# A change to a kernel

A Trainium2 kernel in raw Bass. Each change is traced through the code before it is run; then its result is given, and at the end why.

## The inputs

From the reference program:

~~~python
D_MODEL = 1024
BATCH = 1
SEQ = 1024
DEPTH = 1
DEC_BATCH = 8
DEC_SEQ = 16
PAST_LEN = 256
CHUNK = 64
HGRN_BLOCK = CHUNK // 4
A_HEADS = 4
A_DK = 128
A_DV = 128
A_WIDTH = A_HEADS * A_DV
B_WIDTH = D_MODEL // 2
CONV_W = 3
D_FF = 2816
N_IN = 4 * A_WIDTH + 3 * B_WIDTH
EPS = 1e-6
kernel_name = 'hybrid_hgrn2_shortconv_convffn_stream_step'
_drawn_inputs = setup_inputs
def setup_inputs(seed: int = 0) -> dict:
    key = jax.random.key(seed)
    ks = jax.random.split(key, 32)
    D = D_MODEL
    def nrm(k, shape, scale):
        return jax.random.normal(k, shape, jnp.float32) * scale
    return {
        'x_prompt': nrm(ks[0], (BATCH, SEQ, D), 1.0),
        'x_sample': nrm(ks[1], (DEC_BATCH, DEC_SEQ, D), 1.0),
        'state_hgrn': nrm(ks[2], (DEPTH, DEC_BATCH, A_HEADS, A_DK, A_DV), 0.5),
        'state_conv': nrm(ks[3], (DEPTH, DEC_BATCH, CONV_W - 1, B_WIDTH), 1.0),
        'state_ffn_conv': nrm(ks[4], (DEPTH, DEC_BATCH, CONV_W - 1, D_FF), 1.0),
        'c_prompt': nrm(ks[5], (BATCH, D), 1.0),
        'c_sample': nrm(ks[6], (DEC_BATCH, D), 1.0),
        'w_ada': nrm(ks[7], (DEPTH, D, 6 * D), 0.5 * D ** -0.5),
        'b_ada': nrm(ks[8], (DEPTH, 6 * D), 0.02),
        'g_pre_mix': 1.0 + nrm(ks[9], (DEPTH, D), 0.05),
        'g_post_mix': 1.0 + nrm(ks[10], (DEPTH, D), 0.05),
        'g_pre_ffn': 1.0 + nrm(ks[11], (DEPTH, D), 0.05),
        'g_post_ffn': 1.0 + nrm(ks[12], (DEPTH, D), 0.05),
        'w_in': nrm(ks[13], (DEPTH, D, N_IN), D ** -0.5),
        'hgrn_lb_logits': nrm(ks[14], (DEPTH, A_WIDTH), 1.0),
        'hgrn_norm': 1.0 + nrm(ks[15], (DEPTH, A_DV), 0.05),
        'w_pa': nrm(ks[16], (DEPTH, A_WIDTH, D), A_WIDTH ** -0.5),
        'conv_w': nrm(ks[17], (DEPTH, CONV_W, B_WIDTH), CONV_W ** -0.5),
        'w_pb': nrm(ks[18], (DEPTH, B_WIDTH, D), B_WIDTH ** -0.5),
        'w_bgate': nrm(ks[19], (DEPTH, D, 2 * D), D ** -0.5),
        'w_o': nrm(ks[20], (DEPTH, D, D), D ** -0.5),
        'w_up': nrm(ks[21], (DEPTH, D, 2 * D_FF), D ** -0.5),
        'ffn_conv_w': nrm(ks[22], (DEPTH, CONV_W, D_FF), CONV_W ** -0.5),
        'w_down': nrm(ks[23], (DEPTH, D_FF, D), D_FF ** -0.5),
    }
def setup_inputs(seed=0):
    import zlib
    import numpy as np
    out = dict(_drawn_inputs(seed))
    spreads = {}
    factors = {'state_hgrn': 8.0, 'g_post_mix': 3.64, 'g_post_ffn': 4.1, 'hgrn_norm': 5.395}
    for name, (base, spread) in spreads.items():
        noise = np.random.default_rng([zlib.crc32(name.encode()), seed]).standard_normal(out[name].shape)
        drawn = base * np.exp(spread * noise) if base else spread * noise
        out[name] = __import__('jax').numpy.asarray(drawn.astype(out[name].dtype))
    for name, factor in factors.items():
        out[name] = (out[name] * factor).astype(out[name].dtype)
    return out
~~~

## The kernel

This version passes the check below. Parts that the changes do not touch are left out, as marked.

~~~python
from contextlib import ExitStack
import concourse.bass as bass
from concourse import mybir
P = 128
F32 = mybir.dt.float32
F32R = mybir.dt.float32r
U32 = mybir.dt.uint32
ALU = mybir.AluOpType
ACT = mybir.ActivationFunctionType
NEG_HUGE = -3.0e38
LN_FLOOR = 2.0 ** -63
EPS = 1e-6
class Link:
    def __init__(self, eng, sem, base=0):
        self.eng, self.sem, self.base, self.n = eng, sem, base, 0
# ... lines 16 to 19 left out
def build_trunk(nc, io):
    NP_, D = io["x_prompt"].shape[1:]
# ... lines 22 to 25 left out
    H = AW // P
    T = NP_ + NB * LS
    KD = D // P
# ... lines 29 to 31 left out
    NPT = NP_ // P
    NG, G = 3, T // 3
    C = NB + 1
    HALF = D // 2
# ... lines 36 to 39 left out
    gate_scratch = nc.dram_tensor("gate_rows_scratch", (2, C, D), F32, kind="Internal").ap()
    kfv_scratch = nc.dram_tensor("k_logf_v_scratch", (3, P, H, T), F32, kind="Internal").ap()
    x1_scratch = nc.dram_tensor("x_after_mixer_scratch", (T, D), F32, kind="Internal").ap()
    top = ExitStack()
    sems, kept, parts = {}, {}, [1]
    def sem(name):
        if name.startswith(("ws_", "late_")):
            if name not in kept:
                kept[name] = nc.alloc_semaphore(name)
            return kept[name]
        if name not in sems:
            sems[name] = nc.alloc_semaphore(f"{name}_part{parts[0]}")
        return sems[name]
# ... lines 53 to 57 left out
    def hold(sp, name, value):
        sp.wait_ge(sem(name), value)
        sp.sem_inc(sem("sp_passed"), 1)
    def sb(ctx, name, shape, dt=F32, side="left"):
        return ctx.enter_context(nc.sbuf_tensor(name, shape, dt, side=side))
    def pb(ctx, name, shape):
        return ctx.enter_context(nc.psum_tensor(name, shape, F32))
    def f32(ap):
        return ap.bitcast(F32)
    PASSES = ((0, 0), (0, 1), (1, 0))
    SLOTS = 2
    def give_slots(eng, names):
        for name in names:
            eng.sem_inc(sem(name), SLOTS)
    def pairs(eng, count, body):
        with eng.Fori(0, count // 2, 1) as i:
            for s in range(2):
                body(i, s)
    def start_at_one(eng, names):
        for name in names:
            eng.sem_inc(sem(name), 1)
    class WeightStream:
        def __init__(self, name, raw, halves):
            self.name, self.raw, self.halves = name, raw, halves
        def start(self, eng):
            eng.sem_inc(sem(self.name + "_lo"), SLOTS)
            eng.sem_inc(sem(self.name + "_mm"), SLOTS * NG)
        def load(self, sp, u, s, src, raw=None):
            k = src.shape[0] // P
            if raw is None:
                raw = self.raw[:, s, 0:k * P].rearrange("p (k m) -> p k m", m=P)
            hold(sp, self.name + "_lo", u * 2 + (s + 1))
            sp.dma_start(raw, src.rearrange("(k p) m -> p k m", p=P)).then_inc(sem(f"{self.name}_in{s}"), 16)
        def split(self, pool, u, s, k, raw=None):
            if raw is None:
                raw = self.raw[:, s, :k * P].rearrange("p (k m) -> p k m", m=P)
# ... lines 94 to 96 left out
            pool.tensor_tensor(hi, raw, ones[:, 0:1].unsqueeze(1).to_broadcast([P, k, P]), ALU.mult) \
                .then_inc(sem(self.name + "_hi"), 1)
            pool.wait_ge(sem(self.name + "_hi"), u * 2 + (s + 1))
            pool.tensor_tensor(lo, raw, f32(hi), ALU.subtract).then_inc(sem(self.name + "_lo"), 1)
        def high(self, act, u, s, k):
            raw, hi = self.raw[:, s, :k * P], self.halves[:, s, 0, :k * P]
            act.wait_ge(sem(f"{self.name}_in{s}"), u * 16 + 16)
            act.wait_ge(sem(self.name + "_mm"), u * (2 * NG) + (s + 1) * NG)
            act.activation(hi, raw, ACT.Copy).then_inc(sem(self.name + "_hi"), 1)
        def low(self, pool, u, s, k):
            pool.wait_ge(sem(self.name + "_hi"), u * 2 + (s + 1))
            pool.tensor_tensor(self.halves[:, s, 1, :k * P], self.raw[:, s, :k * P], f32(self.halves[:, s, 0, :k * P]),
                               ALU.subtract).then_inc(sem(self.name + "_lo"), 1)
        def product(self, pe, u, s, k, moving, bank, between=None):
            pe.wait_ge(sem(self.name + "_lo"), u * 2 + (s + 3))
            for g in range(NG):
                out, free, value = bank(g)
                pe.wait_ge(sem(free), value)
                for j, (a, b) in enumerate(PASSES):
# ... lines 116 to 129 left out
    with top:
# ... lines 131 to 142 left out
        before_h = ExitStack()
        wada_first = sb(before_h, "w_ada_first", [P, KD, 2 * D])
        before_h.close()
        h = sb(top, "h", [P, 2, KD, T], F32R)
        Q = sb(top, "q", [P, H, T], side="right")
        M = sb(top, "middle", [P, KD, T])
# ... lines 149 to 165 left out
        def halves_of_h(pool, name, u, s, full):
# ... lines 167 to 173 left out
            pool.tensor_tensor(h[:, 1, :, tok], buf, f32(h[:, 0, :, tok]), ALU.subtract).then_inc(sem(name + "_lo"), 1)
# ... lines 175 to 210 left out
        mixer = ExitStack()
# ... lines 212 to 216 left out
        ROUND = 2 * D
        SLICES = 4
        ada = sb(mixer, "ada_rest", [P, 4, C * KD])
        ctx = ExitStack()
        with ctx:
# ... lines 222 to 224 left out
            arow = sb(ctx, "ada_rows", [P, HALF])
            tiny = sb(ctx, "lb_steps", [P, 8, H])
            assert NPT == 2 * SLICES and ROUND == 2 * D
            xt = [wada[:, t // 2, t % 2 * D:(t % 2 + 1) * D] for t in range(NPT)] + [Q[:, 3, 0:D]]
            junk = sb(ctx, "squares", [P, D])
# ... lines 230 to 232 left out
            first_psum = ExitStack()
            pT = pb(first_psum, "p_xT", [P, 2, 2, 512])
            pcol = pb(first_psum, "p_cols", [P, 2, 512])
            first_psum.close()
# ... lines 237 to 240 left out
            ft = [M[:, n, :] for n in range(4)]
            kst, lst, vst = (M[:, 4 + n, :] for n in range(3))
            AFTER = (2, 2, 2, 1, 1, 0)
            assert sum(AFTER) == KD and H == 4 and ROUND == 4 * HALF
# ... lines 245 to 247 left out
            def low_part(eng, g, k, name):
# ... lines 249 to 251 left out
                eng.tensor_tensor(h[:, 1, k, piece(g)], M[:, k, piece(g)], f32(h[:, 0, k, piece(g)]), ALU.subtract) \
# ... lines 253 to 257 left out
            def qfi_sync(sp):
# ... lines 259 to 261 left out
                sp.sem_inc(sem("ada_done"), SLICES)
# ... lines 263 to 306 left out
            def qfi_gpsimd(pool):
# ... lines 308 to 321 left out
                with pool.Fori(0, 2, 1) as i:
                    for n in range(2, 8):
                        ws.split(pool, i * 3 + n // 2, n % 2, KD)
            def qfi_scalar(act):
# ... lines 326 to 333 left out
                for t in range(NT):
                    act.wait_ge(sem(f"x_in{t}"), 16)
                    link(act.activation(junk[:, :], xt[t], ACT.Square, accum_out=stat[:, t, 0:1]))
                    link(act.activation(stat[:, t, 1:2], stat[:, t, 0:1], ACT.Ln, scale=1.0 / D, bias=eps[:, :]))
# ... lines 338 to 344 left out
                for g in range(NG):
                    for k in range(KD):
                        tok = slice(g * G, min((g + 1) * G, NP_))
                        act.activation(h[:, 0, k, tok], M[:, k, tok], ACT.Identity, scale=scale1[:, k, 0:1],
                                       bias=shift1[:, k, 0:1]).then_inc(sem("h_hi"), 1)
                    if g == 1:
                        act.wait_ge(sem("h_sample"), 2)
                        act.activation(h[:, 0, :, NP_:], M[:, :, NP_:], ACT.Copy).then_inc(sem("h_sample_hi"), 1)
                for g in range(NG):
                    for k in range(KD // 2):
                        act.wait_ge(sem("h_hi"), g * KD + k + 1)
                        prompt = M[:, k, g * G:min((g + 1) * G, NP_)]
# ... lines 357 to 359 left out
                for i in range(2):
                    for n in range(2):
                        u, s, hd = i * 3, n, i * 2 + n
                        ws.arrived(act, u, s)
                        act.activation(by_group(Q[:, hd, :]), groups(ps[s]), ACT.Silu).then_inc(sem(f"qfi_pfree{s}"), 1)
# ... lines 365 to 387 left out
                    for n in range(2):
# ... lines 389 to 392 left out
                        act.activation(by_group(vst[:, :]), groups(ps[s]), ACT.Copy).then_inc(sem(f"qfi_pfree{s}"), 1)
# ... lines 394 to 397 left out
            def qfi_vector(dve):
                def keep_tile(t):
                    dve.wait_ge(sem("in_xT"), t + 1)
                    dve.tensor_copy(M[:, :, t * P:(t + 1) * P], pT[:, t % 2].rearrange("p a (k t) -> p (a k) t", t=P)) \
# ... lines 402 to 414 left out
                for n, r in enumerate(stack_rows):
# ... lines 416 to 420 left out
                dve.tensor_tensor(tiny[:, 0], lg, lg, ALU.subtract).then_inc(sem("lb_shifted"), 1)
# ... lines 422 to 424 left out
                link(dve.tensor_tensor(tiny[:, 4], tiny[:, 3], tiny[:, 3], ALU.subtract))
# ... lines 426 to 444 left out
                def modulated_samples():
                    sample = M[:, :, NP_:].rearrange("p k (b l) -> p k b l", l=LS)
                    for n, (op, par) in enumerate(((ALU.mult, scale1), (ALU.add, shift1))):
# ... lines 448 to 450 left out
                for g in range(NG):
                    for k in range(KD // 2, KD):
                        dve.wait_ge(sem("h_hi"), g * KD + k + 1)
                        prompt = M[:, k, g * G:min((g + 1) * G, NP_)]
# ... lines 455 to 461 left out
                for hd in range(H):
# ... lines 463 to 467 left out
                    link(dve.scalar_tensor_tensor(step[0], z, 0.0, step[1], ALU.min, ALU.subtract))
# ... lines 469 to 472 left out
                    dve.sem_inc(sem(f"qfi_pfree{s}"), 1)
# ... lines 474 to 487 left out
            def qfi_tensor(pe):
                def ada_slice(k, w):
                    for j in range(4):
                        last = pe.matmul(pada[32 * j:32 * j + 32, :], cs[:, k, :], w[:, j * HALF:(j + 1) * HALF],
# ... lines 492 to 512 left out
                for k in range(KD):
# ... lines 514 to 518 left out
                    if k == 5:
                        pe.wait_ge(sem("rows_in"), 16 * N_ROWS_IN)
                        for n, r in enumerate(stack_rows):
# ... lines 522 to 568 left out
        rec = ExitStack()
# ... lines 570 to 602 left out
        def chunk_act(act, x, u, s, levels, at_level):
# ... lines 604 to 606 left out
            for l in range(levels):
# ... lines 608 to 617 left out
                if l == 1:
                    act.wait_ge(sem(x + "vT"), c + 1)
                    act.activation(vt[:, :], pt[:, :], ACT.Copy).then_inc(sem(x + "vt"), 1)
# ... lines 621 to 625 left out
            act.activation(kdt[:, :], pt[:, :], ACT.Copy).then_inc(sem(x + "kdt"), 1)
# ... lines 627 to 633 left out
        def chunk_dve(dve, x, u, s, tok, levels, state_update, at_level):
            c = u * 2 + s
            L2, T1 = 2 * levels, levels + 1
            R_, K_, Q_ = R[:, s, :], Kc[:, s, :], Q[:, :, tok]
# ... lines 638 to 641 left out
            def take_diagonal():
                dve.wait_ge(sem(x + "diag"), c + 1)
                dve.wait_ge(sem(x + "taken"), c * T1 + 1)
                dve.sem_inc(sem("dve_passed"), 1)
                dve.copy_predicated(heads(A[:, :]), ident[:, :].bitcast(U32).unsqueeze(1).to_broadcast([P, H, P]),
                                    heads(px[:, :])).then_inc(sem(x + "taken"), 1)
            def take(l):
                dve.wait_ge(sem(x + "lev"), c * levels + (l + 1))
                dve.wait_ge(sem(x + "taken"), c * T1 + (l + 2))
                dve.sem_inc(sem("dve_passed"), 1)
# ... lines 652 to 657 left out
            for l in range(levels):
# ... lines 659 to 661 left out
                half = lambda ap: ap.rearrange("p (n t) -> p n t", t=hh)
# ... lines 663 to 673 left out
                dve.tensor_tensor(blocks(Kl[:, l % 2, :], l)[:, :, 0, :], half(El[:, l % 2, :]), k[:, :, 0, :],
# ... lines 675 to 689 left out
                .then_inc(sem(x + "on"), 1)
        def chunk_step(pe, x, u, s, tok, levels, step, inter, state_product):
# ... lines 692 to 699 left out
            elif step == "diagonal":
                chunk_in(pe, x, u, s)
                pe.wait_ge(sem(x + "lnms"), c + 1)
                for hd in range(H):
                    last = pe.matmul(head(px, hd), head(Kc[:, s, :], hd), Q[:, hd, tok], start=True, stop=True)
# ... lines 705 to 717 left out
                    pe.wait_ge(sem(x + "on"), c + 1)
# ... lines 719 to 739 left out
        TM, SG = M[:, 0:KB, :], M[:, KB:KB + H, :]
        U0 = N_QFI // 2
        FIRST_COL = (4 * AW + BW, 4 * AW + 2 * BW, 4 * AW)
        S0 = [M[:, b // 2, b % 2 * HW:(b % 2 + 1) * HW] for b in range(NB)]
# ... lines 744 to 769 left out
        def level_masks(pool):
# ... lines 771 to 786 left out
            pool.sem_inc(sem("masks_ready"), 1)
# ... lines 788 to 793 left out
        def g_scalar(act):
            def g_out(m):
                hd, g = m // NG, m % NG
                ws.arrived(act, U0 + hd // 2, hd % 2, g)
                act.activation(SG[:, hd, g * G:(g + 1) * G], ring[:, g, 0:G], ACT.Copy) \
# ... lines 799 to 805 left out
        def g_vector(dve):
            def states():
# ... lines 808 to 824 left out
                dve.sem_inc(sem("s_state"), H)
# ... lines 826 to 831 left out
            dve.sem_inc(sem("gates_ready"), 1)
# ... lines 833 to 903 left out
        def tile_source(q):
            j, n = divmod(q, 3)
            if q == TILES:
                return w_bgate[:, D:D + P]
# ... lines 908 to 927 left out
        def ring_sync(sp):
            def load_prompt_chunk(c):
# ... lines 930 to 934 left out
                for dst, src in ((RL[:, s, 0, :], kfv_scratch[1, :, :, tok]), (KQ[:, s, 0, :], kfv_scratch[0, :, :, tok]),
                                 (KQ[:, s, 1, :], Q[:, :, tok]), (Vc[:, s, :], kfv_scratch[2, :, :, tok])):
# ... lines 937 to 970 left out
        def ring_scalar(act):
# ... lines 972 to 985 left out
            def v_out(c):
# ... lines 987 to 990 left out
                act.activation(vt[:, :], pt[:, :], ACT.Copy).then_inc(sem("p_vt"), 1)
            def kd_out(c):
# ... lines 993 to 995 left out
                act.activation(kdt[:, :], pt[:, :], ACT.Copy).then_inc(sem("p_kdt"), 1)
# ... lines 997 to 1004 left out
            def c_out(j, g):
                ws.arrived(act, *slot(3 * j), g)
                act.activation(y[:, g * G:(g + 1) * G], ring[:, g, 0:G], ACT.Copy).then_inc(sem(f"ring{g}"), 1)
# ... lines 1008 to 1046 left out
        def ring_vector(dve):
# ... lines 1048 to 1061 left out
            def take_diagonal(c):
# ... lines 1063 to 1066 left out
                dve.sem_inc(sem("dve_passed"), 1)
                dve.copy_predicated(heads(A[:, :]), ident[:, :].bitcast(U32).unsqueeze(1).to_broadcast([P, H, P]),
                                    heads(po[:, :])).then_inc(sem("p_taken"), 1)
            def take(c, l):
# ... lines 1071 to 1076 left out
                dve.sem_inc(sem("dve_passed"), 1)
# ... lines 1078 to 1095 left out
            def normed(c):
                dve.wait_ge(sem("p_rs"), c + 1)
                dve.scalar_tensor_tensor(Q[:, :, tokens(c)], heads(po[:, :]), a_norm, heads(Kd[:, :]), ALU.mult, ALU.mult) \
# ... lines 1099 to 1191 left out
        def ring_tensor(pe):
# ... lines 1193 to 1260 left out
                    return
                pe.wait_ge(sem("p_sq"), c + 1)
                pe.wait_ge(sem("p_state"), (c + 1) * H)
                pe.matmul(px[:, :], ones[:, :], Qb[:, :], start=True, stop=True).then_inc(sem("p_ms"), 1)
            def steps_at(done):
                for c in range(CHUNKS):
                    for run, (step, which) in zip(RUNS[c], in_order(c)):
                        if run == done:
                            level(which, step) if isinstance(step, int) else step(which)
            for q in range(TILES):
                ws.product(pe, *slot(q), KD, h, lambda g: (ring[:, g, :], f"ring{g}", H + q),
# ... lines 1272 to 1277 stand in the diff
        sg = sb(mix_bufs, "gate_sigmoid", [P, T])
        gated = sb(mix_bufs, "gated", [P, T])
        U_MIX = (N_QFI + 4 * KB) // 2
        HALVES = ((D, io["w_pb"][0], U_MIX), (0, io["w_pa"][0], U_MIX + KD))
        def mix_sync(sp):
            def turn(n, j):
                col, w_proj, u0 = HALVES[n]
                ws.load(sp, j + u0, 0, w_bgate[:, bass.ds(j * P + col, P)])
                ws.load(sp, j + u0, 1, w_proj[:, bass.ds(j * P, P)])
            with sp.Fori(1, KD, 1) as j:
                turn(0, j)
            turn(1, 0)
            turn(1, 1)
            sp.wait_ge(sem("branch_hi"), 2 * H)
            sp.wait_ge(sem("branch_lo"), 2 * H)
            for k in range(H):
# ... lines 1294 to 1303 stand in the diff
                    local = j + n * KD
                    ws.product(pe, j + u0, 0, KD, h, two_slots(pmix, "mix", local, 0))
                    if isinstance(j, int):
                        pe.wait_ge(sem("branch_lo"), (n + 1) * H)
                    ws.product(pe, j + u0, 1, H, branch, two_slots(pmix, "mix", local, 1))
                turn(0)
                with pe.Fori(1, KD, 1) as j:
                    turn(j)
        def mix_scalar(act):
            act.wait_ge(sem("p_state"), H * CHUNKS)
            for k in range(H):
                for g in range(NG):
                    act.wait_ge(sem(f"ring{g}"), H + 3 * k + 3)
                act.activation(branch[:, 0, k, :], TM[:, k, :], ACT.Copy).then_inc(sem("branch_hi"), 1)
            act.activation(SG, SG, ACT.Silu).then_inc(sem("silu_g"), 1)
            for n, (_, _, u0) in enumerate(HALVES):
                if n == 1:
                    ws.arrived(act, u0 - 1, 1)
# ... lines 1322 to 1331 stand in the diff
                dve.wait_ge(sem("branch_hi"), k + 1)
                dve.tensor_tensor(branch[:, 1, k, :], TM[:, k, :], f32(branch[:, 0, k, :]), ALU.subtract) \
                    .then_inc(sem("branch_lo"), 1)
            dve.wait_ge(sem("branch_lo"), H)
            for n, (_, _, u0) in enumerate(HALVES):
                if n == 1:
                    for k in range(H):
                        dve.wait_ge(sem("branch_hi"), H + k + 1)
                        dve.tensor_tensor(branch[:, 1, k, :], Q[:, k, :], f32(branch[:, 0, k, :]), ALU.subtract) \
                            .then_inc(sem("branch_lo"), 1)
                def first_half(j):
                    ws.arrived(dve, j + u0, 1)
                    dve.wait_ge(sem("mix_pfree0"), j + 2)
                    dve.tensor_tensor(M[:, bass.ds(j, 1), :].rearrange("p a (g t) -> p (a g) t", t=G), by_group(sg[:, :]),
                                      groups(pmix[1]), ALU.mult).then_inc(sem("mix_pfree1"), 1)
                def second_half(j):
                    z = M[:, bass.ds(j, 1), :]
                    dve.wait_ge(sem("mix_pfree0"), j + (KD + 2))
                    dve.wait_ge(sem("mix_z"), j + 1)
                    for g in range(NG):
                        part = slice(g * G, (g + 1) * G)
                        ws.arrived(dve, j + u0, 1, g)
                        dve.tensor_tensor(gated[:, part], sg[:, part], pmix[1][:, g, 0:G], ALU.mult) \
                            .then_inc(sem("mix_pfree1" if g == NG - 1 else "mix_gated"), 1)
                        if g == NG - 1:
                            dve.wait_ge(sem("mix_pfree1"), j + (KD + 2))
# ... lines 1358 to 1363 stand in the diff
                        first_half(j)
                        if j == 0:
                            dve.wait_ge(sem("silu_g"), 1)
                        dve.tensor_tensor(Q[:, j, :], Q[:, j, :], SG[:, j, :], ALU.mult).then_inc(sem("readout_gated"), 1)
                    dve.wait_ge(sem("readout_gated"), H)
# ... lines 1369 to 1376 stand in the diff
                start_at_one(sp, ["mix_pfree0", "mix_pfree1", "mix_z"])
                start_at_one(sp, ["s_" + n for n in CHUNK_STARTS])
                qfi_sync(sp)
                g_sync(sp)
                ring_sync(sp)
                mix_sync(sp)
            @block.gpsimd
            def _(pool):
                qfi_gpsimd(pool)
                g_gpsimd(pool)
                ring_gpsimd(pool)
                mix_gpsimd(pool)
# ... lines 1389 to 1406 left out
        mix_bufs.close()
        mixer.close()
# ... lines 1409 to 1412 left out
        def load_gate(sp, dst, n, sample, sem_name):
            if sample:
                for b in range(NB):
                    sp.dma_start(dst[b * LS:(b + 1) * LS, :], gate_scratch[n, b + 1:b + 2, :].to_broadcast([LS, D])) \
                        .then_inc(sem(sem_name), 16)
            else:
                sp.dma_start(dst, gate_scratch[n, 0:1, :].to_broadcast([P, D])).then_inc(sem(sem_name), 16)
        x_rows, x_sample_rows = token_rows("x_prompt", "x_sample")
        out_sum = M[:, :, :].rearrange("p k t -> p (k t)").rearrange("p (t a n) -> p t a n", a=2, n=HALF)
        def out_tile(t):
            return M[:, :, :].rearrange("p k t -> p (k t)")[:, t * D:(t + 1) * D]
        y_rows, y_sample_rows = token_rows("y_prompt", "y_sample")
# ... lines 1425 to 1432 stand in the diff
        ff = sb(late, "mlp_hidden", [P, 2, 2, T], F32R, "right")
        U = sb(late, "gate_in", [P, 2 + NP_], side="right")
        y = sb(late, "gate_conv", [P, T], side="right")
        mid_psum = ExitStack()
        pm = pb(mid_psum, "p_m", [P, 2, 2, 512])
        pT = pb(mid_psum, "p_x1T", [P, 2, 2, 512])
        mid_psum.close()
        ctx = ExitStack()
        with ctx:
            wup = WeightStream("wup", wup_raw, sb(ctx, "wup_halves", [P, 2, 2, KD * P], F32R))
            mid_only = ExitStack()
            X = sb(mid_only, "x_tile_mid", [P, 2, D])
            ps = [pb(ctx, f"p_up{s}", [P, NG, 512]) for s in range(2)]
            pdn = pb(ctx, "p_down", [P, 2, 512])
            raw = [Q[:, 0, 0:D], Q[:, 1, 0:D], Q[:, 2, 0:D], Q[:, 3, 0:D], X[:, 0, :], X[:, 1, :], Q[:, 0, 0:D], Q[:, 1, 0:D]]
            full, mix_gate = Q[:, 0:1, 0:D], Q[:, 2, 0:D]
            xn = (Q[:, 1, 0:D], Q[:, 3, 0:D])
            mid_stat = sb(mid_only, "stat_mid", [P, 8])
            mid_only.close()
# ... lines 1452 to 1459 stand in the diff
                return pT[:, 1 - s]
            def last_full(t):
                return (xn[1] if t == NPT - 1 else full[:, 0, :]).rearrange("p (k t) -> p k t", t=P)
            room = Q[:, :, :].rearrange("p h t -> p (h t)")
            gate = [room[:, n * D:(n + 1) * D] for n in range(2)]
            small = room[:, 4 * D:]
            Us = small[:, 0:NB * (2 + LS)].rearrange("p (b t) -> p b t", t=2 + LS)
            fw, stat = small[:, 160:163], small[:, 192:192 + NT * 5].rearrange("p (t n) -> p t n", n=5)
            Xo = [room[:, 2 * D:3 * D], room[:, 3 * D:4 * D], wd_raw[:, 0], wd_raw[:, 1], wup.raw[:, 0], wup.raw[:, 1]]
            assert NB * (2 + LS) <= 160 and 192 + NT * 5 <= 4 * (T - D)
            TURNS, DOWNS = KF // 2, NT * 2
            fcw = cols[:, o_fcw:o_fcw + 3 * KF].rearrange("p (w f) -> p w f", f=KF)
# ... lines 1472 to 1481 left out
                       (new_conv[:, n_s:], io["conv_prompt"].rearrange("a b w (k p) -> (a b w k) p", p=P))]
            def history_psum(n):
                return ps[n // 4][0:HISTORY[n][0].shape[1], 2, (n % 4) * P:(n % 4 + 1) * P]
            last_sums = (pdn, ps[0][:, 0:2, :], ps[1][:, 0:2, :])
            AHEAD = len(last_sums)
            with nc.Block() as block:
                @block.sync
                def _(sp):
                    give_slots(sp, ["mid_xT", "mid_pT", "mid_lo"])
                    wup.start(sp)
                    start_at_one(sp, ["m_mm", "mid_xn", "x1_out0", "x1_out1"])
# ... lines 1493 to 1501 stand in the diff
                    sp.wait_ge(sem("wo_lo"), KD)
                    def load_x(u, s, src, normed):
                        if normed is not None:
                            hold(sp, "mid_xn", normed + 1)
                        hold(sp, f"x1_out{s}", u * 16 + 1)
                        sp.dma_start(X[:, s, :], src).then_inc(sem(f"x_mid_in{s}"), 16)
                    def store(u, s, dst):
                        hold(sp, "x1", u * 2 + s + 1)
                        sp.dma_start(dst, X[:, s, :]).then_inc(sem(f"x1_out{s}"), 16)
                    load_x(0, 0, x_rows(0), None)
                    sp.wait_ge(sem("z_hi"), 2)
                    sp.wait_ge(sem("z_lo"), 2)
                    wup.load(sp, 0, 0, w_gate[:, 0:P], first_raw[0])
                    wup.load(sp, 0, 1, w_val[:, 0:P], first_raw[1])
                    with sp.Fori(0, NPT // 2 - 1, 1) as i:
# ... lines 1517 to 1537 left out
                    with sp.Fori(0, TURNS - 1, 1) as g:
# ... lines 1539 to 1555 left out
                    for n, (src, dst) in enumerate(HISTORY):
# ... lines 1557 to 1559 left out
                        sp.wait_ge(sem("y"), t + 1)
                        sp.dma_start(y_rows(t) if t < NPT else y_sample_rows, Xo[t % len(Xo)]).then_inc(sem(f"y_out{t}"), 16)
                        if t >= 2 and t - 2 + len(Xo) < NT:
                            sp.wait_ge(sem(f"y_out{t - 2}"), 16)
                            load_x1(t - 2 + len(Xo))
                    sp.wait_ge(sem("history_out"), 16 * len(HISTORY))
                    for t in range(NT):
                        sp.wait_ge(sem(f"y_out{t}"), 16)
                @block.gpsimd
                def _(pool):
                    def z_lo(t, s):
                        pool.wait_ge(sem("z_hi"), t + 1)
# ... lines 1572 to 1578 stand in the diff
                    z_lo(3, 1)
                    wup.split(pool, 0, 1, KD, first_raw[1])
                    with pool.Fori(0, 2, 1) as i:
                        for s in range(2):
                            z_lo(i * 2 + s + 4, s)
                            halves_of_h(pool, "mid", i, s, full)
                    z_lo(NPT, 0)
                    for t in range(4, NPT - 2):
                        halves_of_h(pool, "mid", t // 2, t % 2, full)
                    def up_tiles(u, f):
                        wup.low(pool, u + f, 0, KD)
                        wup.low(pool, u + f, 1, KD)
                    def down_tile(g):
# ... lines 1592 to 1594 left out
                        pool.tensor_tensor(hi, wd_raw[:, :, :], ones[:, 0:1].unsqueeze(1).to_broadcast([P, 2, D]),
                                           ALU.mult).then_inc(sem("wd_hi"), 1)
                        pool.wait_ge(sem("wd_hi"), g + 1)
                        pool.tensor_tensor(lo, wd_raw[:, :, :], f32(hi), ALU.subtract).then_inc(sem("wd_lo"), 1)
# ... lines 1599 to 1602 left out
                    with pool.Fori(1, TURNS - 1, 1) as g:
                        up_tiles(g * 2, 1)
                        down_tile(g)
                        up_tiles(g * 2, 2)
                    up_tiles(KF - 2, 1)
                    pool.wait_ge(sem("wd_in"), TURNS * 16)
                    wup.arrived(pool, KF - 1, 1)
                    pool.tensor_tensor(wd_last[:, 0], wd_raw[:, :, :], ones[:, 0:1].unsqueeze(1).to_broadcast([P, 2, D]),
                                       ALU.mult).then_inc(sem("wd_hi"), 1)
                    pool.wait_ge(sem("wd_hi"), TURNS)
                    pool.tensor_tensor(wd_last[:, 1], wd_raw[:, :, :], f32(wd_last[:, 0]), ALU.subtract).then_inc(sem("wd_lo"), 1)
                @block.scalar
# ... lines 1615 to 1624 stand in the diff
                        t = u * 2 + s
                        link = Link(act, sem("mid_norm"), t * 4)
                        def rstd(at):
                            link(act.activation(mid_stat[:, at + 1:at + 2], mid_stat[:, at:at + 1], ACT.Ln, scale=1.0 / D,
                                                bias=eps[:, :]))
                            act.activation(mid_stat[:, at + 2:at + 3], mid_stat[:, at + 1:at + 2], ACT.Exp, scale=-0.5) \
                                .then_inc(sem("mid_rstd"), 1)
                        act.wait_ge(sem("mid_xT"), t + 1)
                        act.wait_ge(sem("m_mm"), t + 2)
                        link(act.activation(xn[s].rearrange("p (a n) -> p a n", a=2), m_slot(s), ACT.Square,
                                            accum_out=mid_stat[:, 0:1]))
                        rstd(0)
                        if following is not None:
                            z_hi(following, s)
# ... lines 1639 to 1642 left out
                        act.activation(xn[s], X[:, s, :], ACT.Copy, scale=mid_stat[:, 6:7]).then_inc(sem("mid_xn"), 1)
                    with act.Fori(0, NPT // 2 - 1, 1) as i:
# ... lines 1645 to 1649 left out
                    for t in range(NPT - 2, NT):
                        act.wait_ge(sem("mid_h"), t + 1)
                        act.activation(h[:, 0, :, t * P:(t + 1) * P], last_full(t), ACT.Copy).then_inc(sem("mid_hi"), 1)
                    act.preload_act_table_set("silu_and_others")
                    def hidden(g, f, last=False):
# ... lines 1655 to 1659 left out
                        act.activation(U[:, 2:2 + 2 * G].rearrange("p (g t) -> p g t", t=G), gate[:, 0:2, 0:G], ACT.Copy) \
                            .then_inc(sem("gate_rows"), 1)
                        act.activation(U[:, 2 + 2 * G:], gate[:, 2, 0:REST], ACT.Copy).then_inc(sem("gate_rows"), 1)
                        act.activation(Us[:, :, 2:], gate[:, 2, REST:G].rearrange("p (b t) -> p b t", t=LS), ACT.Copy) \
# ... lines 1664 to 1671 left out
                        if last:
                            act.wait_ge(sem("x1_out0"), 16 * (NPT // 2 + 1) + 1)
                            act.wait_ge(sem("x1_out1"), 16 * (NPT // 2) + 1)
                            act.activation(ff_last[f][:, 0, :], y[:, :], ACT.Copy).then_inc(sem("ff_hi"), 1)
                        else:
                            act.wait_ge(sem("down_mm"), g * DOWNS + 1)
                            act.activation(ff[:, 0, f, :], y[:, :], ACT.Copy).then_inc(sem("ff_hi"), 1)
                    with act.Fori(0, TURNS - 1, 1) as g:
# ... lines 1680 to 1686 left out
                    for t in range(NT):
                        if t == AHEAD:
                            act.wait_ge(sem("history_T"), 1)
                            for n, (src, _) in enumerate(HISTORY):
                                act.activation(rows[0:src.shape[1], n, :], history_psum(n), ACT.Copy).then_inc(sem("history_rows"), 1)
                        for half in range(2):
                            act.wait_ge(sem("out_added"), 2 * t + half + 1)
                            link(act.activation(y[:, half * HALF:(half + 1) * HALF], out_sum[:, t, half, :], ACT.Square,
                                                accum_out=stat[:, t, half:half + 1]))
                            if half == 0:
                                link(act.activation(stat[:, t, 2:3], stat[:, t, 0:1], ACT.Identity, scale=1.0 / D,
                                                    bias=eps[:, :]))
                        link(act.activation(stat[:, t, 3:4], stat[:, t, 1:2], ACT.Ln, scale=1.0 / D, bias=stat[:, t, 2:3]))
# ... lines 1700 to 1709 stand in the diff
                        dve.wait_ge(sem("mid_rstd"), t * 2 + 1)
                        dve.wait_ge(sem("gate_mix_in"), 16)
                        if sample:
                            dve.wait_ge(sem("gate_mix_s_in"), 16 * NB)
                        dve.scalar_tensor_tensor(m_slot(s), m_slot(s), mid_stat[:, 2:3], flat(mix_gate), ALU.mult,
                                                 ALU.mult).then_inc(sem("m_scaled"), 1)
                        dve.wait_ge(sem("m_scaled"), t + 1)
                        dve.wait_ge(sem(f"x_mid_in{s}"), u * 16 + 16)
                        dve.tensor_tensor(flat(X[:, s, :]), flat(X[:, s, :]), m_slot(s), ALU.add).then_inc(sem("x1"), 1)
                    residual(0, 0, False)
                    residual(0, 1, False)
                    with dve.Fori(0, NPT // 2 - 1, 1) as i:
# ... lines 1722 to 1725 left out
                    def low_half(t):
# ... lines 1727 to 1729 left out
                        dve.tensor_tensor(h[:, 1, :, tok], last_full(t), f32(h[:, 0, :, tok]), ALU.subtract) \
# ... lines 1731 to 1752 left out
                    def hidden(g, f):
# ... lines 1754 to 1772 left out
                        dve.sem_inc(sem("wup_pfree1"), 1)
                    def low(g, f, into=None):
                        hi, lo = (ff[:, 0, f, :], ff[:, 1, f, :]) if into is None else (into[:, 0, :], into[:, 1, :])
                        dve.wait_ge(sem("ff_hi"), g * 2 + f + 1)
                        dve.tensor_tensor(lo, y[:, :], f32(hi), ALU.subtract).then_inc(sem("ff_lo"), 1)
# ... lines 1778 to 1800 left out
                    with dve.Fori(2, TURNS - 1, 1) as g:
# ... lines 1802 to 1812 left out
                    for t in range(NT):
                        for half in range(2):
                            part = out_sum[:, t, half, :]
                            dve.wait_ge(sem("last_mm"), 2 * t + half + 1)
                            dve.wait_ge(sem("down_free"), (TURNS - 2) * DOWNS + 2)
                            dve.tensor_tensor(part, part, last_sums[t % AHEAD][:, half, :], ALU.add).then_inc(sem("out_added"), 1)
# ... lines 1819 to 1822 left out
                        dve.wait_ge(sem("out_gated"), t + 1)
                        dve.wait_ge(sem("out_rstd"), t + 1)
                        dve.wait_ge(sem(f"x1_in{t}"), 16)
                        dve.scalar_tensor_tensor(Xo[t % len(Xo)], gated_into(t), stat[:, t, 4:5], Xo[t % len(Xo)], ALU.mult,
                                                 ALU.add).then_inc(sem("y"), 1)
                @block.tensor
                def _(pe):
                    def out_product(t, s):
                        pe.wait_ge(sem("z_lo"), t + 1)
                        if not isinstance(t, int) or t >= 2:
                            pe.wait_ge(sem("x1"), t - 1)
                        for half in range(2):
# ... lines 1835 to 1841 stand in the diff
                        t = u * 2 + s
                        pe.wait_ge(sem("mid_xn"), t + 2)
                        pe.wait_ge(sem("mid_pT"), t + 1)
                        for k in range(KD):
# ... lines 1846 to 1863 stand in the diff
                        for s in range(2):
                            out_product(i * 2 + s + 2, s)
                            to_channels(i, s)
                    out_product(NPT, 0)
                    to_channels(NPT // 2 - 1, 0)
                    to_channels(NPT // 2 - 1, 1)
                    def first_up(s, g):
                        pe.wait_ge(sem("wup_lo"), s + 3)
                        pe.wait_ge(sem("mid_lo"), SLOTS + 3 * (g + 1))
                        for j, (a, b) in enumerate(PASSES):
                            for kt in range(KD):
                                last = pe.matmul(ps[s][:, g, 0:G], wup.halves[:, s, a, kt * P:(kt + 1) * P],
# ... lines 1876 to 1891 left out
                    def down(g):
                        pe.wait_ge(sem("ff_lo"), g * 2 + 3)
                        pe.wait_ge(sem("wd_lo"), g + 2)
                        for n in range(DOWNS):
                            t, half = n // 2, n % 2
                            pe.wait_ge(sem("down_free"), g * DOWNS + (n + 1))
                            for j, (a, b) in enumerate(PASSES):
                                for f in range(2):
                                    last = pe.matmul(pdn[:, half, :], ff[:, a, f, t * P:(t + 1) * P],
                                                     wd[:, b, f, half * HALF:(half + 1) * HALF],
# ... lines 1902 to 1904 left out
                    with pe.Fori(1, TURNS - 1, 1) as g:
# ... lines 1906 to 1910 left out
                    def last_part(t, half, last):
                        out = last_sums[t % AHEAD][:, half, :]
                        for j, (a, b) in enumerate(PASSES):
                            for f in range(2):
                                hidden = ff_last[f][:, a, t * P:(t + 1) * P] if last else ff[:, a, f, t * P:(t + 1) * P]
                                weights = (wd_last if last else wd)[:, b, f, half * HALF:(half + 1) * HALF]
# ... lines 1917 to 1922 left out
                    for t in range(AHEAD):
                        if t:
                            pe.wait_ge(sem(f"wup_pfree{t - 1}"), KF + 1)
                        for half in range(2):
                            last_part(t, half, False)
                    pe.wait_ge(sem("ff_lo"), (TURNS - 1) * 2 + 3)
                    pe.wait_ge(sem("wd_lo"), TURNS + 1)
                    for t in range(AHEAD):
                        for half in range(2):
                            last_part(t, half, True).then_inc(sem("last_mm"), 1)
                    for t in range(AHEAD, NT):
                        if t == AHEAD:
                            pe.wait_ge(sem("conv_read"), KF + 1)
                            for n, (src, dst) in enumerate(HISTORY):
                                transposed = pe.transpose(history_psum(n), src, ident[:, :])
                            transposed.then_inc(sem("history_T"), 1)
                        for half in range(2):
                            pe.wait_ge(sem("out_added"), 2 * (t - AHEAD) + half + 1)
                            last_part(t, half, False)
                            last_part(t, half, True).then_inc(sem("last_mm"), 1)
        late.close()
_ORDER = ["x_prompt", "x_sample", "state_hgrn", "state_conv", "state_ffn_conv", "c_prompt", "c_sample", "w_ada",
          "b_ada", "g_pre_mix", "g_post_mix", "g_pre_ffn", "g_post_ffn", "w_in", "hgrn_lb_logits", "hgrn_norm",
          "w_pa", "conv_w", "w_pb", "w_bgate", "w_o", "w_up", "ffn_conv_w", "w_down"]
# ... lines 1947 to 1958 left out
def kernel(**inputs):
# ... lines 1960 to 1964 left out
    io = {name: nc.dram_tensor(name, a.shape, F32, kind="ExternalInput").ap() for name, a in arrays.items()}
    outs = output_shapes({name: tuple(a.shape) for name, a in arrays.items()})
    for name, shape in outs.items():
        io[name] = nc.dram_tensor(name, tuple(shape), F32, kind="ExternalOutput").ap()
# ... lines 1969 to 1971 left out
~~~

## The check

Each version is built for the chip and then run in the instruction-level simulator with its race detector on. The run must end, and the outputs must be finite and agree with the reference within bounds. A version can fail by a data race, a semaphore race, a deadlock, NaN or inf, wrong values, a read of memory that it has not written, or a refusal by the build. The simulator fills memory that was never written with NaN and refuses most reads of bytes that still belong to an earlier tile. The race detector takes semaphore waits and drains, with what follows from them, as order. Queue order serves between TensorE's matmuls and transposes, except in the row-tile case below; on another engine it does not order a compute instruction's write after an earlier compute instruction's read, whatever the distance. It also counts as data races, when nothing orders them, two engines on one PSUM bank and 32-partition quadrant, reads included; two matmuls from different row tiles of one tiling mode into one bank and quadrant; and two Pool instructions in which different Q7 cores both read or both write the same 16 partitions, the cores being counted from each operand's start partition. A wait on an engine's compute instruction covers its earlier compute instructions. Most reads of SBUF or PSUM bytes last written under another tensor's name are refused, padding included.

## Change 1, to the kernel above

~~~diff
--- before.py
+++ after.py
@@ -1272,6 +1272,14 @@
                            lambda run: steps_at(q * 9 + run + 1))
             mean_squares(CHUNKS - 1)
         rec.close()
+        early_wo = ExitStack()
+        wo = sb(early_wo, "w_o_halves", [P, KD, 2, D], F32R, "right")
+        early_wo.close()
+        WO_ORDER, WO_EARLY = (0, 1, 2, 3, 6, 7, 4, 5), 2
+        def wo_half(b, k):
+            return wo[:, KD - 1 - k, b, :]
+        def z_slot(s):
+            return h[:, :, :, (NPT - 1 + s) * P:(NPT + s) * P]
         mix_bufs = ExitStack()
         branch = sb(mix_bufs, "branch", [P, 2, H, T], F32R)
         pmix = [work, ring]
@@ -1294,10 +1302,15 @@
                 sp.dma_start(Q[:, k, 0:D], io["w_o"][0, k * P:(k + 1) * P, :]).then_inc(sem(f"late_wo_in{k}"), 16)
             with sp.Fori(2, KD, 1) as j:
                 turn(1, j)
+            sp.wait_ge(sem("early_wo_lo"), WO_EARLY)
+            for k in range(WO_EARLY):
+                sp.dma_start(Q[:, k, 0:D], io["w_o"][0, (k + 6) * P:(k + 7) * P, :]).then_inc(sem(f"late_wo_in{k}"), 16)
         def mix_gpsimd(pool):
             with pool.Fori(1, 2 * KD, 1) as j:
                 ws.split(pool, j + U_MIX, 0, KD)
                 ws.split(pool, j + U_MIX, 1, H)
+            pool.wait_ge(sem("early_z_hi"), 1)
+            pool.tensor_tensor(z_slot(0)[:, 1], M[:, :, 0:P], f32(z_slot(0)[:, 0]), ALU.subtract).then_inc(sem("early_z_lo"), 1)
         def mix_tensor(pe):
             for n, (_, _, u0) in enumerate(HALVES):
                 def turn(j):
@@ -1322,10 +1335,18 @@
                     act.wait_ge(sem("readout_gated"), H)
                     for k in range(H):
                         act.activation(branch[:, 0, k, :], Q[:, k, :], ACT.Copy).then_inc(sem("branch_hi"), 1)
-                with act.Fori(0, KD, 1) as j:
+                def sigmoid(j):
                     ws.arrived(act, j + u0, 0)
                     act.wait_ge(sem("mix_pfree1"), j + (n * KD + 1))
                     act.activation(by_group(sg[:, :]), groups(pmix[0]), ACT.Sigmoid).then_inc(sem("mix_pfree0"), 1)
+                with act.Fori(0, KD - n, 1) as j:
+                    sigmoid(j)
+            for k in range(WO_EARLY):
+                act.wait_ge(sem(f"late_wo_in{k}"), 16)
+                act.activation(wo_half(0, k), Q[:, k, 0:D], ACT.Copy).then_inc(sem("early_wo_hi"), 1)
+            sigmoid(KD - 1)
+            act.wait_ge(sem("early_z"), 1)
+            act.activation(z_slot(0)[:, 0], M[:, :, 0:P], ACT.Copy).then_inc(sem("early_z_hi"), 1)
         def mix_vector(dve):
             dve.wait_ge(sem("late_prompt_state"), 16)
             for k in range(H):
@@ -1358,6 +1379,8 @@
                         else:
                             dve.wait_ge(sem("mix_gated"), j * (NG - 1) + (g + 1))
                         last = dve.tensor_tensor(z[:, :, part], z[:, :, part], gated[:, part].unsqueeze(1), ALU.add)
+                        if g == 0 and isinstance(j, int):
+                            last.then_inc(sem("early_z"), 1)
                     last.then_inc(sem("mix_z"), 1)
                 if n == 0:
                     for j in range(H):
@@ -1369,8 +1392,13 @@
                     with dve.Fori(H, KD, 1) as j:
                         first_half(j)
                 else:
-                    with dve.Fori(0, KD, 1) as j:
+                    with dve.Fori(0, KD - 1, 1) as j:
                         second_half(j)
+                    for k in range(WO_EARLY):
+                        dve.wait_ge(sem("early_wo_hi"), k + 1)
+                        dve.tensor_tensor(wo_half(1, k), Q[:, k, 0:D], f32(wo_half(0, k)), ALU.subtract) \
+                            .then_inc(sem("early_wo_lo"), 1)
+                    second_half(KD - 1)
         with nc.Block() as block:
             @block.sync
             def _(sp):
@@ -1425,8 +1453,6 @@
         w_gate, w_val, w_dn = w_up[:, 0:DFF], w_up[:, DFF:], io["w_down"][0]
         w_o = io["w_o"][0]
         late = ExitStack()
-        wo = sb(late, "w_o_halves", [P, 2, KD, D], F32R, "right")
-        late.close()
         wup_raw = sb(late, "wup_raw", [P, 2, KD * P], side="right")
         wd_raw = sb(late, "w_down_raw", [P, 2, D], side="right")
         wd = sb(late, "w_down_halves", [P, 2, 2, D], F32R, "right")
@@ -1452,8 +1478,6 @@
             ff_last = (sb(ctx, "mlp_hidden_last", [P, 2, T], F32R), h[:, :, 0, :])
             wd_last = h[:, :, 1:3, 0:D]
             first_raw = [M[:, :, s * P:(s + 1) * P] for s in range(2)]
-            def z_slot(s):
-                return h[:, :, :, (NPT - 1 + s) * P:(NPT + s) * P]
             def m_slot(s):
                 return pm[:, 1 - s]
             def t_slot(s):
@@ -1493,9 +1517,11 @@
                     start_at_one(sp, ["wup_pfree0", "wup_pfree1"])
                     give_slots(sp, ["down_free"])
                     start_at_one(sp, ["wd_lo", "down_mm", "conv_read", "ff_lo"])
-                    for k in range(H, KD):
-                        if k >= H + 2:
-                            sp.wait_ge(sem("wo_lo"), k - H - 1)
+                    sp.sem_inc(sem("wo_hi"), WO_EARLY)
+                    sp.sem_inc(sem("wo_lo"), WO_EARLY)
+                    for name in ("z_hi", "z_lo"):
+                        sp.sem_inc(sem(name), 1)
+                    for k in (4, 5):
                         sp.dma_start(raw[k], w_o[k * P:(k + 1) * P, :]).then_inc(sem(f"wo_in{k}"), 16)
                     sp.wait_ge(sem("wo_lo"), 3)
                     load_gate(sp, mix_gate, 0, False, "gate_mix_in")
@@ -1572,7 +1598,6 @@
                         z = z_slot(s)
                         pool.tensor_tensor(z[:, 1], M[:, :, bass.ds(t * P, P)], f32(z[:, 0]), ALU.subtract) \
                             .then_inc(sem("z_lo"), 1)
-                    z_lo(0, 0)
                     z_lo(1, 1)
                     z_lo(2, 0)
                     wup.split(pool, 0, 0, KD, first_raw[0])
@@ -1615,10 +1640,9 @@
                 def _(act):
                     def z_hi(t, s):
                         act.activation(z_slot(s)[:, 0], M[:, :, bass.ds(t * P, P)], ACT.Copy).then_inc(sem("z_hi"), 1)
-                    z_hi(0, 0)
-                    for k in range(KD):
-                        act.wait_ge(sem(f"late_wo_in{k}" if k < H else f"wo_in{k}"), 16)
-                        act.activation(wo[:, 0, k, :], raw[k], ACT.Copy).then_inc(sem("wo_hi"), 1)
+                    for k in WO_ORDER[WO_EARLY:]:
+                        act.wait_ge(sem(f"wo_in{k}" if k in (4, 5) else f"late_wo_in{k % 6}"), 32 if k >= 6 else 16)
+                        act.activation(wo_half(0, k), raw[k], ACT.Copy).then_inc(sem("wo_hi"), 1)
                     z_hi(1, 1)
                     act.preload_act_table_set("natural_log_exp_and_others")
                     def norms(u, s, following):
@@ -1700,10 +1724,10 @@
                         act.activation(stat[:, t, 4:5], stat[:, t, 3:4], ACT.Exp, scale=-0.5).then_inc(sem("out_rstd"), 1)
                 @block.vector
                 def _(dve):
-                    for k in range(KD):
-                        dve.wait_ge(sem("wo_hi"), k + 1)
-                        dve.tensor_tensor(wo[:, 1, k, :], raw[k], f32(wo[:, 0, k, :]), ALU.subtract) \
-                            .then_inc(sem("wo_lo"), 1)
+                    for n, k in enumerate(WO_ORDER):
+                        if n >= WO_EARLY:
+                            dve.wait_ge(sem("wo_hi"), n + 1)
+                            dve.tensor_tensor(wo_half(1, k), raw[k], f32(wo_half(0, k)), ALU.subtract).then_inc(sem("wo_lo"), 1)
                     def residual(u, s, sample):
                         t = u * 2 + s
                         flat = lambda ap: ap.rearrange("p (a n) -> p a n", a=2)
@@ -1835,7 +1859,7 @@
                             for j, (a, b) in enumerate(PASSES):
                                 for k in range(KD):
                                     last = pe.matmul(m_slot(s)[:, half, :], z_slot(s)[:, a, k, :],
-                                                     wo[:, b, k, half * HALF:(half + 1) * HALF],
+                                                     wo_half(b, k)[:, half * HALF:(half + 1) * HALF],
                                                      start=(j == 0 and k == 0), stop=(j == 2 and k == KD - 1))
                         last.then_inc(sem("m_mm"), 1)
                     def to_channels(u, s):
@@ -1846,18 +1870,14 @@
                             last = pe.transpose(t_slot(s)[:, k // 4, (k % 4) * P:(k % 4 + 1) * P], xn[s][:, k * P:(k + 1) * P],
                                                 ident[:, :])
                         last.then_inc(sem("mid_xT"), 1)
-                    for j, (a, b) in enumerate(((0, 0), (1, 0), (0, 1))):
-                        if j == 1:
-                            pe.wait_ge(sem("z_lo"), 1)
-                        for k in range(KD):
-                            if a == 0:
-                                if k == 0 and b == 0:
-                                    pe.wait_ge(sem("z_hi"), 1)
-                                pe.wait_ge(sem(("wo_hi", "wo_lo")[b]), k + 1)
+                    pe.wait_ge(sem("z_lo"), 1)
+                    for n, k in enumerate(WO_ORDER):
+                        for j, (a, b) in enumerate(((0, 0), (1, 0), (0, 1))):
+                            pe.wait_ge(sem(("wo_hi", "wo_lo")[b]), n + 1)
                             for half in range(2):
                                 last = pe.matmul(m_slot(0)[:, half, :], z_slot(0)[:, a, k, :],
-                                                 wo[:, b, k, half * HALF:(half + 1) * HALF],
-                                                 start=(j == 0 and k == 0), stop=(j == 2 and k == KD - 1))
+                                                 wo_half(b, k)[:, half * HALF:(half + 1) * HALF],
+                                                 start=(n == 0 and j == 0), stop=(n == KD - 1 and j == 2))
                     last.then_inc(sem("m_mm"), 1)
                     out_product(1, 1)
                     with pe.Fori(0, NPT // 2 - 1, 1) as i:
~~~

### Trace

1. Hunks in order.
 - (a) `wo` becomes `[P, KD, 2, D]`, allocated on the right after `rec.close()` and released at once. `wo_half(b, k)` uses index `KD-1-k`, and `z_slot` moves up.
 - (b) `mix_sync` reloads Q rows 0 and 1 with w_o blocks 6 and 7 after `early_wo_lo` reaches 2.
 - (c) `mix_gpsimd` adds the low half of z slot 0 in `h`.
 - (d) `mix_scalar` peels the last sigmoid, puts two w_o copies before it and one z copy after it.
 - (e) `mix_vector` increments `early_z`, peels `second_half(KD-1)` and adds two low halves.
 - (f) The late `wo` allocation goes.
 - (g) Late sync increments `wo_hi` and `wo_lo` by 2, `z_hi` and `z_lo` by 1, and loads only k = 4, 5.
 - (h) Late Pool drops `z_lo(0, 0)`, late ACT drops `z_hi(0, 0)`, and ACT and DVE follow `WO_ORDER`.
 - (i) PE's first product runs k by k.

2. Space.
 - T is 1152, so `h` takes 73728 bytes, `M` 36864, `Q` 18432 and `wo` 65536 per partition.
 - The `ws` stream's buffers and the small tensors of `top` are in left-out lines, so no total can be formed.
 - Each k of `wo` takes 8192 bytes. The early k = 0, 1 have indices 7 and 6, the upper 16 KiB of the tensor.
 - `branch`, `sg` and `gated` are on the left, so their growth meets the low indices first. Those are written only in the late block, under the `wo` name.
 - The printed lines do not show whether index 6 stays clear of `gated`.

3. Late aliases. `wup_raw`, `wd_raw`, `wd` and `ff` reuse `wo` bytes as they did before. Indices 7 and 6 are written in the mix block under `w_o_halves` and read in the late block. No printed write by a later tensor comes between.

4. Can the mix block's Q reload overtake its readers?
 - The first loads give `late_wo_in0` and `late_wo_in1` 16. ACT waits for that, copies, and increments `early_wo_hi`.
 - DVE waits for 1 and then 2, subtracts, and increments `early_wo_lo`.
 - Sync waits for 2 before the second load. Both readers are covered, and the total becomes 32, which late ACT asks for at k = 6, 7 (`k % 6` is 0, 1).

5. Progress.
 - For n = 1, ACT runs sigmoids j = 0 to 6, then the two copies, then sigmoid 7.
 - DVE runs second halves 0 to 6, then the low halves, then second half 7.
 - ACT's copies need only DMAs issued before sync's Fori from 2. Sigmoid 7 needs `mix_pfree1` at 16: one start, eight from the first half, seven from j = 0 to 6. No cycle arises.

6. Is z complete when ACT copies tokens 0 to 127?
 - `early_z` is attached to the g = 0 addition with j an int, which happens only for j = 7. That addition covers tokens 0 to 383 of row 7, and earlier DVE work wrote rows 0 to 6.
 - The remaining g = 1, 2 writes start at token 384.
 - The copy writes `h` tokens 896 to 1023. PE's last read of `h` is the slot-0 product of j = 7, and `ws.arrived(act, j + u0, 0)` in sigmoid 7 waits for it.
 - Pool follows `early_z_hi`, so its write of the low half comes after the same product. Both operands are in SBUF, which is legal for Pool.

7. Counts in the late block.
 - `WO_ORDER[2:]` is 2, 3, 6, 7, 4, 5, six increments by ACT. With sync's 2 the final value is 8, matching waits up to n + 1 = 8.
 - DVE likewise brings `wo_lo` from 2 to 8, which meets `sp.wait_ge(sem("wo_lo"), KD)`.
 - `wo_lo` at 3 now means that k = 2 is done, so loading `mix_gate` into Q row 2 is free.
 - `z_lo(1, 1)` waits for `z_hi` 2: one from sync, one from ACT.

8. Does each wait on a semaphore that sync primes know that the priming has happened?
 - PE first waits `z_lo` at 1. Sync increments `z_lo` after `wo_hi` and `wo_lo`. The only other source, Pool, comes after ACT's `z_hi(1, 1)`, which follows sync's wo_in DMAs. PE's waits are thus ordered after the priming.
 - `z_hi(1, 1)` on ACT comes after `wo_in5`, a DMA that sync issues after priming. That is ordered too.

9. The same question for DVE.
 - Its first instruction in the late block is now `dve.wait_ge(sem("wo_hi"), n + 1)` with n = 2, so value 3. Nothing from sync is waited for before it.
 - Sync's `sp.sem_inc(sem("wo_hi"), WO_EARLY)` comes after many other sync increments.
 - ACT's printed start is k = 2 with `late_wo_in2` at 16, k = 3, then k = 6 and 7 with `late_wo_in0` and `late_wo_in1` at 32. All those DMAs were issued in the previous block, so none waits for this block's sync.
 - ACT can therefore make four `wo_hi` increments before sync makes its 2. Value 3 can be met by sync's 2 plus ACT's first, or by ACT's first three alone.
 - Value 4 has the same ambiguity. From k = 4 on, the wait for `wo_in4` orders ACT behind sync.

10. Does that matter for data? The data stay right: sync gives at most 2, so value 3 always includes ACT's k = 2 copy. Yet different increments can meet the wait, and sync's increment is ordered neither with DVE's wait nor with ACT's increments. The removed loop had no priming and one producer. The names primed in this block before the change, such as `m_mm`, had their first producer behind a wo_in DMA of the same block.

11. PE's new product starts each half once (n = 0, j = 0) and stops at n = 7, j = 2. The two halves are separate 512-column banks, so accumulation stays correct.

12. Weighing: data order, counts and progress close on printed lines, and space rests on left-out lines. The one place left open is the `wo_hi` priming against DVE's wait for 3, independent of timing since the order is absent on every schedule. A semaphore race is the likeliest first failure. If the detector accepts the ambiguity, a pass would follow; the riskiest access is then ACT's write into `h`, closed by the `ws.arrived` of sigmoid 7.

Verdict before the run: it fails with a semaphore race (chance of passing: 42 in 100).

### Result

The version failed with a semaphore race.

~~~text
SemaphoreRace: DVE (I-7184) waits for semaphore $118 wo_hi_part2 >= 3, which can be met by Activation (I-6815) (incremented it to 1), Activation (I-6817) (incremented it to 2), Activation (I-6819) (incremented it to 3) and also by Activation (I-6815) (incremented it to 1), SP (I-6402) (incremented it to 6): on hardware the wait may pass after either.
~~~

## Trying a fix

Step 9 found it: `wo_hi_part2` at 3 is DVE's wait at n = 2; Activation's counts 1, 2, 3 meet it before SP's priming, which reached 6. Each priming must precede its producer's increments; `wo_lo` has the same pair of sources, so both move.

~~~diff
--- before.py
+++ after.py
@@ -1518,6 +1518,4 @@
                     give_slots(sp, ["down_free"])
                     start_at_one(sp, ["wd_lo", "down_mm", "conv_read", "ff_lo"])
-                    sp.sem_inc(sem("wo_hi"), WO_EARLY)
-                    sp.sem_inc(sem("wo_lo"), WO_EARLY)
                     for name in ("z_hi", "z_lo"):
                         sp.sem_inc(sem(name), 1)
@@ -1641,4 +1639,5 @@
                     def z_hi(t, s):
                         act.activation(z_slot(s)[:, 0], M[:, :, bass.ds(t * P, P)], ACT.Copy).then_inc(sem("z_hi"), 1)
+                    act.sem_inc(sem("wo_hi"), WO_EARLY)
                     for k in WO_ORDER[WO_EARLY:]:
                         act.wait_ge(sem(f"wo_in{k}" if k in (4, 5) else f"late_wo_in{k % 6}"), 32 if k >= 6 else 16)
@@ -1725,4 +1724,5 @@
                 @block.vector
                 def _(dve):
+                    dve.sem_inc(sem("wo_lo"), WO_EARLY)
                     for n, k in enumerate(WO_ORDER):
                         if n >= WO_EARLY:
~~~

ACT alone now raises `wo_hi`, from 2 to 8, and DVE alone `wo_lo`, so each count has one ordered meaning and every printed wait keeps its value. SP still primes `z_hi` and `z_lo`; their next increments follow `wo_in5`. The new risk is a detector that does not order a `sem_inc` before later increments of its engine. A hidden fault in the right-hand `wo` bytes, which rests on left-out lines, weighs more. Chance of passing: 77 in 100.

The patched version passed the check.

The run confirms the cure: ACT and DVE each prime the count that they raise, and no wait was added; the version was not run on a chip. The change is kept whole. "`wo_lo` has the same pair of sources" is false: its sources were SP and DVE. Its printed waits follow the priming, in SP itself and in PE through `z_lo`. No run shows that this second move was needed. "Each priming must precede" is too strong: ordering the wait behind the priming would serve too.

## Why change 1 failed

For a wait for at least a count, an increment that it did not count and that is large enough to stand in for one that it counted is safe only if ordered after the wait or after the increments that it counted. The sync engine's `sp.sem_inc(sem("wo_hi"), WO_EARLY)` was neither. Before the change `wo_hi` had no priming, and ACT's copies were its one printed producer.

By the code's arithmetic a chip's data are unharmed: the priming adds at most 2, so value 3 includes ACT's k = 2 copy and value 4 its k = 3 copy. The patch therefore makes the count unambiguous rather than mending wrong data. The chip case is not run.

The trace in hindsight. The forecast was right, and step 9 decided it; the message names both sets of increments that step 9 traced. Step 10's finding that the data stay right holds on recount, but its "nor with ACT's increments" is too wide: ACT's last two follow the priming through `wo_in4` and `wo_in5`. Step 12 names only the wait for 3 as open; by step 9 the wait for 4 was open too. Steps 2 and 3 rested on left-out lines; the printed result does not show the layout, though the patched version passed with the same allocations. That pass also leaves steps 4 to 6 and 11 without objection in the simulator.

To carry over. When one engine primes a semaphore that another engine also raises, check, for each wait that different sets of the increments landed by then could meet, that the priming is ordered before the wait or before the other engine's increments, or, where the wait does not count it, after the wait or after the increments counted. Any one of these is enough; totals that come out right do not show it.
